# A change to a kernel

A Trainium2 kernel in Tile. Each change is traced through the code before it is run; then its result is given, and at the end why.

## The inputs

From the reference program:

~~~python
D_MODEL = 1024
BATCH = 1
SEQ = 512
DEPTH = 2
N_EVEN = (DEPTH + 1) // 2
N_ODD = DEPTH // 2
EPS = 1e-6
ROPE_THETA = 10000.0
Q_BLOCK = 128
MLA_HEADS = 8
MLA_Q_LORA = 384
MLA_KV_LORA = 256
MLA_NOPE = 64
MLA_ROPE = 32
MLA_V = 64
DIFF_HEADS = 4
DIFF_HD = 64
DIFF_V = 2 * DIFF_HD
A_IN = MLA_Q_LORA + MLA_KV_LORA + MLA_ROPE + 2 * DIFF_HEADS * 2 * DIFF_HD + DIFF_HEADS * DIFF_V
A_MIX = MLA_HEADS * MLA_V + DIFF_HEADS * DIFF_V
SSM_HEADS = 8
SSM_HEADDIM = 64
SSM_INNER = SSM_HEADS * SSM_HEADDIM
SSM_GROUPS = 2
SSM_STATE = 128
SSM_CONV = 4
SSM_CHUNK = 128
SSM_CONV_DIM = SSM_INNER + 2 * SSM_GROUPS * SSM_STATE
HG_HEADS = 4
HG_EXPAND = 128
HG_VDIM = 128
HG_KDIM_TOTAL = HG_HEADS * HG_EXPAND
HG_WIDTH = HG_HEADS * HG_VDIM
HG_CHUNK = 64
S_IN = SSM_INNER + SSM_CONV_DIM + SSM_HEADS + 2 * HG_KDIM_TOTAL + 2 * HG_WIDTH
S_MIX = SSM_INNER + HG_WIDTH
D_FF = -(-8 * D_MODEL // (3 * 256)) * 256
kernel_name = 'hybrid_mla_diffattn_ssd_hgrn2_block'
~~~

The reference program's inputs, by name, type and shape:

~~~text
x: float32 [1, 512, 1024]
norm_mix: float32 [2, 1024]
norm_ffn: float32 [2, 1024]
norm_final: float32 [1024]
a_w_in: float32 [1, 1024, 2208]
a_q_norm: float32 [1, 384]
a_w_uq: float32 [1, 384, 768]
a_kv_norm: float32 [1, 256]
a_w_ukv: float32 [1, 256, 1024]
a_lq1: float32 [1, 64]
a_lk1: float32 [1, 64]
a_lq2: float32 [1, 64]
a_lk2: float32 [1, 64]
a_subln: float32 [1, 128]
a_w_out: float32 [1, 1024, 1024]
s_w_in: float32 [1, 1024, 3592]
s_conv_w: float32 [1, 4, 1024]
s_conv_b: float32 [1, 1024]
s_dt_bias: float32 [1, 8]
s_a_log: float32 [1, 8]
s_d: float32 [1, 8]
s_norm: float32 [1, 512]
h_g_norm: float32 [1, 128]
h_lower_bound: float32 [2, 512]
s_w_out: float32 [1, 1024, 1024]
ffn_gate: float32 [2, 1024, 2816]
ffn_up: float32 [2, 1024, 2816]
ffn_down: float32 [2, 2816, 1024]
~~~

## The kernel

This version passes the check below. Parts that the changes do not touch are left out, as marked.

~~~python
import math
from contextlib import ExitStack
import numpy as np
import concourse.bass as bass
import concourse.tile as tile
from concourse import mybir
F32 = mybir.dt.float32
F32R = mybir.dt.float32r
BF16 = mybir.dt.bfloat16
U8 = mybir.dt.uint8
AF = mybir.ActivationFunctionType
ALU = mybir.AluOpType
AX = mybir.AxisListType
P = 128
D = 1024
T = 512
KD = D // P
NB = T // P
DFF = 2816
MFF = DFF // P
HFF = MFF // 2
EPS = 1e-6
NEG = -3.0e38
LEVELS = [1, 2, 4, 8, 16, 32, 64]
HALVES = [(i + 16) % 32 for i in range(32)]
TURNED = [32 * (i // 16 % 2) + 16 * (i // 32) + i % 16 for i in range(64)]
C_NMIX, C_NFFN, C_NFIN = 0, 16, 32
C_QN, C_KVN, C_CW, C_CB = 40, 43, 45, 77
C_SN, C_GN, C_SUB, C_LB = 85, 89, 90, 91
C_LQ, C_DTB, C_ALOG, C_SD = 99, 355, 363, 371
NPAR = 379
R0, R1 = 8, 12
W0 = 5
PA = 1
SQ = 2, 6
SK = 2, 0
PT = 2
PL = 16, 72
KP = 4
Z0, Z1 = 3, 9
F_D, F_M = 1100, 1200
H0 = 30
H1 = 5
H2 = 520
H3 = 650
H4 = 2500
NL = 6
NP = 5
NQ = 5200
FO = 0, 2, 1
HC = lambda nc: nc.scalar.copy
NSLOT, NTMP, NRAW, NSPL = 37, 10, 4, 8
K_ID, K_ONE, K_TRI, K_MQ, K_MS = 0, 128, 256, 384, 512
K_SEL = 640
K_LV = K_SEL + 1024
K_QE = K_LV + 8 * 128
K_QO = K_QE + T
K_KC = K_QO + T
K_KS = K_KC + T
K_DC = K_KS + T
K_DS = K_DC + T
NCON = K_DS + T
def constants():
# ... lines 64 to 77 left out
    def rope(dim):
        inv = (1.0 / (np.float32(10000.0) ** (np.arange(0, dim, 2, dtype=np.float32) / np.float32(dim)))).astype(np.float32)
        ang = np.arange(T, dtype=np.float32)[:, None] * inv[None, :]
        ang = np.concatenate([ang, ang], axis=-1).astype(np.float32)
        sgn = np.where(np.arange(dim) < dim // 2, -1.0, 1.0).astype(np.float32)
        return np.cos(ang).T, np.sin(ang).T * sgn[:, None]
# ... lines 84 to 90 left out
    c[:, K_KC : K_KC + T] = np.tile(cr, (4, 1))
    c[:, K_KS : K_KS + T] = np.tile(sr, (4, 1))
    cd, sd = rope(64)
    c[:, K_DC : K_DC + T] = np.tile(cd[TURNED], (2, 1))
    c[:, K_DS : K_DS + T] = np.tile(sd[TURNED], (2, 1))
    return c
def weave(main, fill):
    a = b = 0.0
    held = None
    def advance():
        nonlocal b, held
        if held is not None and not held():
            return False
        held = None
# ... lines 105 to 109 left out
        else:
            b = math.inf
        return True
    for step in main:
        if callable(step):
            while not step():
                assert advance() and b < math.inf
        else:
            a += step
            while b < a and advance():
                pass
    while b < math.inf:
        assert advance()
def merge(starts, cost):
    t = 0
    live = list(starts)
    while live:
        for item in list(live):
            if t < item[0]:
                continue
            for step in item[1]:
                if not callable(step):
                    break
                yield step
# ... lines 134 to 138 left out
def hooked(gen, hooks):
    for n, step in enumerate(gen):
        if n in hooks:
            hooks[n]()
        yield step
def begun(gen, n, cost):
    for _ in range(n):
        next(gen)
        yield cost
def drain(gen):
    for _ in gen:
        pass
class Build:
    def __init__(self, nc, tc, a, ctx, dbg=None):
        self.nc, self.tc, self.a, self.dbg = nc, tc, a, dbg
        pool = lambda name, **k: ctx.enter_context(tc.tile_pool(name=name, bufs=1, **k))
# ... lines 155 to 171 left out
    def name(self, s):
        self.n += 1
        return f"{s}_{self.n}"
    def slot(self, s="t", dt=F32):
        return self.sp.tile([P, T], dt, name=self.name(s), tag="slot", bufs=NSLOT)
    def tmp(self, s="u", dt=F32):
        return self.sp.tile([P, T], dt, name=self.name(s), tag="tmp", bufs=NTMP)
    def small(self, n, s="v", rows=P, bufs=2):
        t = self.mp.tile([P, n], F32, name=self.name(s), tag=f"s_{s}", bufs=1 if n == 32 else bufs)
        return t if rows == P else t[0:rows]
    def keep(self, n, s, dt=F32, rows=P):
        t = self.cp.tile([P, n], dt, name=s, tag=s)
        return t if rows == P else t[0:rows]
    def tables(self):
        self.tc.keep_in_program_order(self.nc.scalar.preload_act_table_set("natural_log_exp_and_others"))
    def bank(self, tag):
        return self.pp.tile([P, T], F32, name=self.name(tag), tag=tag, bufs={"mm": 3, "at": 4, "o": 1}[tag])
    def tap(self, name, ap):
        if self.dbg is not None and name in self.dbg:
            self.nc.sync.dma_start(out=self.dbg[name], in_=ap)
# ... lines 192 to 212 left out
    def ffn_order(self, l):
        a, o = self.a, []
        for half in range(2):
            o += [(f"gu{l}", half * HFF + m, a["w_gu"][l, half * HFF + m], 2 * D, 512) for m in range(HFF)]
            o += [(f"dn{l}", half * KD + m, a["w_down"][l, half, m], HFF * P, 512) for m in range(KD)]
        return o
    def fetch(self, upto):
        while self.fetched < min(upto, len(self.groups)):
            src = self.groups[self.fetched]
            n = src.shape[1]
            raw = self.wp.tile([P, D], F32, name=self.name("wr"), tag="wr", bufs=NRAW)[:, 0:n]
            self.nc.sync.dma_start(out=raw, in_=src)
            self.raw[self.fetched] = raw
            self.fetched += 1
    def cut_one(self):
# ... lines 228 to 231 left out
        hi = self.wp.tile([P, 512], F32R, name=self.name("wh"), tag="wh", bufs=NSPL)[:, 0 : e - c]
        lo = self.wp.tile([P, 512], F32R, name=self.name("wl"), tag="wl", bufs=NSPL)[:, 0 : e - c]
# ... lines 234 to 250 left out
    def tick(self, now):
        self.ticks += 1
        for item in [i for i in self.waiting if i[0] <= self.ticks]:
            self.waiting.remove(item)
            item[1]()
        if self.cut < min(self.spent + NSPL, len(self.pieces)) and (self.ticks % 2 or self.cut < now + 4):
            self.cut_one()
    def defer(self, n, f):
        self.waiting.append((self.ticks + n, f))
    def piece(self, p):
        while self.cut <= p:
            self.cut_one()
        return self.have[p]
    def use(self, p):
        while self.spent < p:
            del self.have[self.spent]
            self.spent += 1
    def weights(self, key, c):
        return self.chunks[key, c]
    def mm3(self, out, lh, ll, rh, rl, start, stop):
        mm = self.nc.tensor.matmul
        mm(out, lh, rh, start=start, stop=False)
        mm(out, lh, rl, start=False, stop=False)
        mm(out, ll, rh, start=False, stop=stop)
    def featmajor(self, ps, w, tile, ah, al, ks=None):
# ... lines 276 to 292 left out
    def tokmajor(self, ps, w, ah, al, b):
        n = len(ah)
        blk = slice(b * P, (b + 1) * P)
        for k in range(n):
            p = w[0] + k
            hi, lo = self.piece(p)
            self.mm3(ps, ah[k][:, blk], al[k][:, blk], hi, lo, k == 0, k == n - 1)
            if b == NB - 1:
                self.use(p + 1)
            self.tick(p)
            yield 650
    def tokmajor4(self, key, ah, al, evac):
        w = self.weights(key, 0)
        for b in range(NB):
            ps = self.bank("mm")
            yield from self.tokmajor(ps, w, ah, al, b)
            evac(b, ps)
    def first_tiles(self, w, then, now=None, before=None):
        pa, pb = self.bank("mm"), self.bank("mm")
        most, last = range(KD - 1), range(KD - 1, KD)
# ... lines 313 to 316 left out
        row = self.xp.tile([P, T], F32, name=self.name("row"), tag="row")
# ... lines 318 to 324 left out
        def go():
            rest()
            then(pa, pb, row)
        self.defer(W0, go)
        return row
    def root(self, r, v, ln, f=1.0):
        nc = self.nc
        nc.scalar.activation(out=ln, in_=v, func=AF.Ln, scale=f)
        nc.scalar.activation(out=r, in_=ln, func=AF.Exp, scale=-0.5)
        nc.vector.tensor_tensor(out=ln, in0=r, in1=r, op=ALU.mult)
        nc.vector.scalar_tensor_tensor(out=ln, in0=ln, scalar=-0.5 * f, in1=v, op0=ALU.mult, op1=ALU.mult)
        nc.vector.scalar_tensor_tensor(out=r, in0=ln, scalar=1.5, in1=r, op0=ALU.add, op1=ALU.mult)
    def rstd(self, acc, n, out, pre=None, post=None, by=1.0):
        nc = self.nc
        stt = nc.vector.scalar_tensor_tensor
        hi, lo = self.tmp("acch", F32R), self.tmp("accl", F32R)
        self.split(hi, lo, acc)
        def rest():
            ps = self.bank("at")
            nc.tensor.matmul(ps, self.onesr, hi, start=True, stop=False)
            nc.tensor.matmul(ps, self.onesr, lo, start=False, stop=True)
            r, u, v = acc, out, ps
            if pre is not None:
                v = self.tmp("rv")
                nc.vector.tensor_tensor(out=v, in0=ps, in1=pre, op=ALU.mult)
            nc.scalar.activation(out=r, in_=v, func=AF.Ln, scale=1.0 / n, bias=self.eps)
            nc.scalar.activation(out=r, in_=r, func=AF.Exp, scale=-0.5)
            stt(out=u, in0=r, scalar=-0.5 / n, in1=r, op0=ALU.mult, op1=ALU.mult)
            stt(out=u, in0=v, scalar=n * EPS, in1=u, op0=ALU.add, op1=ALU.mult)
            stt(out=out, in0=u, scalar=1.5, in1=r, op0=ALU.add, op1=ALU.mult)
            if post is not None:
                stt(out=out, in0=out, scalar=by, in1=post, op0=ALU.mult, op1=ALU.mult)
        return rest
    def tokens(self, row):
        nc = self.nc
        t, r = self.tmp("dg"), self.small(4, "rs", bufs=4)
        split = lambda ap: ap.rearrange("p (b t) -> p b t", b=NB)
        nc.vector.tensor_tensor(out=split(t), in0=split(row), in1=self.ident.unsqueeze(1).broadcast_to([P, NB, P]), op=ALU.mult)
        nc.vector.tensor_reduce(out=r, in_=split(t), axis=AX.X, op=ALU.add)
        return r
    def split(self, hi, lo, src, scale=None):
        nc = self.nc
        if scale is None:
            nc.scalar.copy(out=hi, in_=src)
            nc.vector.tensor_tensor(out=lo, in0=src, in1=hi.bitcast(F32), op=ALU.subtract)
        else:
            nc.scalar.activation(out=hi, in_=src, func=AF.Identity, scale=scale)
            nc.vector.scalar_tensor_tensor(out=lo, in0=src, scalar=scale, in1=hi.bitcast(F32), op0=ALU.mult, op1=ALU.subtract)
    def square_into(self, acc, src, first, fast=False):
        nc = self.nc
        if first and fast:
            nc.gpsimd.tensor_tensor(out=acc, in0=src, in1=src, op=ALU.mult)
        elif first:
            nc.scalar.activation(out=acc, in_=src, func=AF.Square)
        else:
            t = self.tmp("sq")
            nc.scalar.activation(out=t, in_=src, func=AF.Square)
            (nc.vector if fast else nc.gpsimd).tensor_tensor(out=acc, in0=acc, in1=t, op=ALU.add)
    def norm_start(self, wcol):
        self.wcol = wcol
        self.acc = self.xp.tile([P, T], F32, name=self.name("acc"), tag="acc")
        if wcol == C_NFIN:
            self.xw = self.xp.tile([P, KD, T], F32, name="xw", tag="xh")
            return
        self.xh = self.xp.tile([P, KD, T], F32R, name=self.name("xh"), tag="xh")
        self.xl = self.xp.tile([P, KD, T], F32R, name=self.name("xl"), tag="xl")
        self.ah = [self.xh[:, k, :] for k in range(KD)]
        self.al = [self.xl[:, k, :] for k in range(KD)]
    def norm_step(self, k, squares=True):
        x = self.x[:, k, :]
        w = self.par[:, self.wcol + k : self.wcol + k + 1]
        if self.wcol != C_NFIN:
            self.split(self.ah[k], self.al[k], x, w)
        if self.wcol == C_NMIX and not squares:
            return
        self.square_into(self.acc, x, k == 0)
        if self.wcol == C_NFIN:
            self.nc.scalar.mul(out=self.xw[:, k, :], in_=x, mul=w)
    def setup(self):
# ... lines 404 to 406 left out
        self.x = self.xp.tile([P, KD, T], F32, name="x", tag="x")
# ... lines 408 to 415 left out
        self.ident = self.con[:, K_ID : K_ID + P]
        self.ones = self.con[:, K_ONE : K_ONE + P]
        self.onesr = self.keep(P, "onesr", F32R)
        self.eps = self.keep(1, "eps")
        nc.gpsimd.tensor_copy(out=self.onesr, in_=self.ones)
        nc.gpsimd.memset(self.eps, EPS)
        self.tri = self.con[:, K_TRI : K_TRI + P]
    def masks(self):
        nc = self.nc
        nc.sync.dma_start(out=self.par[:, C_LQ:], in_=self.a["par"][:, C_LQ:])
        masks = self.table(K_MQ, 256)
        self.identb = self.keep(P, "identb", BF16)
        self.mqb = self.keep(P, "mqb", BF16)
        self.msb = self.keep(T, "msb", BF16)
        nc.gpsimd.tensor_copy(out=self.identb, in_=self.ident)
        nc.gpsimd.tensor_copy(out=self.mqb, in_=masks[:, 0:P])
        nc.gpsimd.tensor_copy(out=self.msb.rearrange("p (c l) -> p c l", c=4), in_=masks[:, P : 2 * P].unsqueeze(1).broadcast_to([P, 4, P]))
    def table(self, col, n=T, rows=P):
        t = self.tmp("tab")
        self.nc.sync.dma_start(out=t[0:rows, 0:n], in_=self.a["con"][0:rows, col : col + n])
        return t
    def attention_layer(self):
        self.k, self.q, self.dqk = {}, {}, {}
        self.dtab = []
        def first(pa, pb, row):
            self.r0 = self.tokens(row)
            for col in (K_DC, K_DS):
                t, o = self.table(col), self.slot("dtab")
                self.nc.gpsimd.tensor_tensor(out=o, in0=t, in1=row, op=ALU.mult)
                self.dtab.append(o)
        def turn(pa, pb):
            self.rotary(0, 0, pa)
            self.rotary(0, 1, pb)
        def squares():
            for k in range(KD):
                self.square_into(self.acc, self.x[:, k, :], k == 0, k == 0 or k > KP)
        self.row0 = self.first_tiles(self.weights("dqk", 0), first, turn, squares)
        self.masks()
        self.dv = [self.slot("dv") for _ in range(4)]
        drain(self.tokmajor4("dv", self.ah, self.al, lambda b, ps: self.nc.scalar.activation(out=self.dv[b], in_=ps, func=AF.Identity, scale=self.r0[:, b : b + 1])))
        self.dh, self.dl, self.mh, self.ml = [], [], [], []
        def main():
            yield from self.diff_attention()
            del self.dv
            yield from self.latent_attention()
        def fill():
            yield from self.diff_projections()
            yield from self.latent_projections()
            yield from self.keys(1)
            yield from self.queries(1)
            for c in (0, 1):
                yield lambda: len(self.dh) >= 2 * c + 2
                yield from self.out_part("out0", c, KD, self.dh[2 * c : 2 * c + 2], self.dl[2 * c : 2 * c + 2])
            yield lambda: len(self.mh) >= 2
            yield from self.out_part("out0", 2, KD, self.mh[0:2], self.ml[0:2])
# ... lines 471 to 473 left out
    def rotary(self, h, c, ps):
        nc = self.nc
        u, sw, o = self.tmp("du"), self.tmp("dsw"), self.tmp("dqk")
        nc.scalar.activation(out=u, in_=ps, func=AF.Identity, scale=1.0 if c else 64.0 ** -0.5)
        nc.vector.stream_shuffle(out=sw, in_=u, mask=HALVES)
        a, b = slice(0, 64), slice(64, P)
        def turn():
            nc.vector.tensor_tensor(out=o, in0=u, in1=self.dtab[0], op=ALU.mult)
            nc.vector.tensor_tensor(out=sw, in0=sw, in1=self.dtab[1], op=ALU.mult)
            if c:
                self.dqk[h, 1] = self.slot("dk")
                nc.gpsimd.tensor_tensor(out=self.dqk[h, 1], in0=o, in1=sw, op=ALU.add)
            else:
                nc.gpsimd.tensor_tensor(out=o, in0=o, in1=sw, op=ALU.add)
        def parts():
            if c == 0:
                t0, t1 = self.slot("dq0"), self.slot("dq1")
                nc.gpsimd.memset(t0[b], 0.0)
                nc.gpsimd.memset(t1[a], 0.0)
                nc.scalar.copy(out=t0[a], in_=o[a])
                nc.scalar.copy(out=t1[b], in_=o[b])
                self.dqk[h, 0] = t0, t1
        self.defer(R0, turn)
        self.defer(R1, parts)
    def diff_projections(self):
        for h in range(1, 4):
            w = self.weights("dqk", h)
            for c in (0, 1):
                ps = self.bank("mm")
                yield from self.featmajor(ps, w, c, self.ah, self.al)
                self.rotary(h, c, ps)
    def latent_projections(self):
        nc, par = self.nc, self.par
        cqh, cql = [self.slot("cqh", F32R) for _ in range(3)], [self.slot("cql", F32R) for _ in range(3)]
        ckh, ckl = [self.slot("ckh", F32R) for _ in range(2)], [self.slot("ckl", F32R) for _ in range(2)]
        accq, acck, kr = self.slot("accq"), self.slot("acck"), self.slot("kr")
        self.ck, self.cq = (ckh, ckl), (cqh, cql)
        self.v = [[self.slot("v")[:, 0:384].rearrange("p (g t f) -> p g t f", t=3, f=64) for _ in range(2)] for _ in range(4)]
        for b in range(NB):
            for j in range(2):
                nc.gpsimd.memset(self.v[b][j][:, :, 1, :], 0.0)
        own = {}
        def scale_kv():
            own["sq"] = self.slot("r0sq")
            nc.gpsimd.tensor_tensor(out=own["sq"], in0=self.row0, in1=self.row0, op=ALU.mult)
            self.rowk = self.slot("rowk")
            own["restk"] = self.rstd(acck, 256, self.rowk, own["sq"], self.row0)
        def spread_kv():
            own["restk"]()
            own["sk"] = self.tokens(self.rowk)
            self.kpe, sh = self.slot("kpe"), self.tmp("sh")
            kc, ks = self.table(K_KC), self.table(K_KS)
            nc.vector.stream_shuffle(out=sh, in_=kr, mask=HALVES)
            nc.gpsimd.tensor_tensor(out=kc, in0=kc, in1=kr, op=ALU.mult)
            nc.vector.tensor_tensor(out=ks, in0=ks, in1=sh, op=ALU.mult)
            nc.vector.tensor_tensor(out=kc, in0=kc, in1=ks, op=ALU.add)
            nc.vector.tensor_tensor(out=self.kpe, in0=kc, in1=self.row0, op=ALU.mult)
        def scale_q():
            own["rowq"] = self.slot("rowq")
            own["restq"] = self.rstd(accq, 384, own["rowq"], own["sq"], self.row0, 96.0 ** -0.5)
        def spread_q():
            own["restq"]()
            self.qtab = []
            for col in (K_QE, K_QO):
                t, q = self.table(col), self.slot("qtab")
                nc.gpsimd.tensor_tensor(out=q, in0=t, in1=own["rowq"], op=ALU.mult)
                self.qtab.append(q)
        hooks = {3 + SK[0] // 8: {SK[0] % 8: scale_kv}, 4 + SK[1] // 8: {SK[1] % 8: spread_kv}}
        for c in range(3):
            w = self.weights("lat", c)
            for j in (2 * c, 2 * c + 1):
                ps = self.bank("mm")
                yield from hooked(self.featmajor(ps, w, j % 2, self.ah, self.al), hooks.get(j, {}))
                if j == 0:
                    low = self.tmp("krl")
                    nc.scalar.copy(out=low[0:64], in_=ps[64:P])
                    nc.vector.tensor_tensor(out=kr[0:64], in0=low[0:64], in1=ps[0:64], op=ALU.add)
                    nc.scalar.copy(out=kr[64:P], in_=kr[0:64])
                elif j < 3:
                    self.square_into(acck, ps, j == 1)
                    self.split(ckh[j - 1], ckl[j - 1], ps, par[:, C_KVN + j - 1 : C_KVN + j])
                else:
                    self.square_into(accq, ps, j == 3)
                    self.split(cqh[j - 3], cql[j - 3], ps, par[:, C_QN + j - 3 : C_QN + j - 2])
        def values(b, ps):
            for j in range(2):
                src = ps[:, 256 * j : 256 * j + 256].rearrange("p (g t f) -> p g t f", g=2, t=2)
                nc.scalar.activation(out=self.v[b][j][:, :, 0::2, :], in_=src, func=AF.Identity, scale=own["sk"][:, b : b + 1])
        yield from hooked(
            self.tokmajor4("uv", ckh, ckl, values),
            {SQ[0]: scale_q, SQ[1]: spread_q},
        )
        yield from self.keys(0)
        yield from self.queries(0)
    def keys(self, c):
        nc = self.nc
        w, first = self.weights("uk", c), 4 * c
        for j in range(2):
            ps = self.bank("mm")
            yield from self.featmajor(ps, w, j, *self.ck)
            ka, kb = self.slot("k"), self.slot("k")
            nc.vector.tensor_tensor(out=ka[0:64], in0=ps[0:64], in1=self.rowk[0:64], op=ALU.mult)
            nc.vector.tensor_tensor(out=kb[64:128], in0=ps[64:128], in1=self.rowk[64:128], op=ALU.mult)
            nc.vector.tensor_copy(out=ka[64:128], in_=self.kpe[64:128])
            nc.vector.tensor_copy(out=kb[0:64], in_=self.kpe[0:64])
            self.k[first + 2 * j], self.k[first + 2 * j + 1] = ka, kb
    def queries(self, c):
        w = self.weights("uq", c)
        for j in range(4):
            h = 4 * c + j
            ps = self.bank("mm")
            yield from self.featmajor(ps, w, j, *self.cq)
            q = self.slot("q")
            self.nc.vector.tensor_tensor(out=q, in0=ps, in1=self.qtab[h % 2], op=ALU.mult)
            self.q[h] = q
    def scores(self, s, qb, k, i):
        nc = self.nc
        n = i * P
        if i:
            nc.tensor.matmul(s[:, 0:n], qb, k[:, 0:n], start=True, stop=True)
        nc.tensor.matmul(s[:, n : n + P], qb, k[:, n : n + P], start=True, stop=False)
        nc.tensor.matmul(s[:, n : n + P], self.identb, self.mqb, start=False, stop=True)
    def softmax(self, s, n, rsum):
        nc = self.nc
        nm = self.small(1, "nm", bufs=8)
        nc.vector.tensor_reduce(out=nm, in_=s[:, 0:n], axis=AX.X, op=ALU.max, negate=True)
        pt = self.tmp("p")
        nc.scalar.activation(out=pt[:, 0:n], in_=s[:, 0:n], func=AF.Exp, bias=nm, accum_out=rsum)
        return pt
    def transposed(self, pt, i):
        nc = self.nc
        n = (i + 1) * P
        tp = self.bank("at")
        for j in range(i + 1):
            nc.tensor.transpose(tp[:, j * P : (j + 1) * P], pt[:, j * P : (j + 1) * P], self.ident)
        pT = self.tmp("pT")
        if i % PT:
            nc.scalar.copy(out=pT[:, 0:n], in_=tp[:, 0:n])
        else:
            nc.vector.tensor_copy(out=pT[:, 0:n], in_=tp[:, 0:n])
        return pT
    def to_features(self, ot, hi, lo, scale=None):
        tp = self.bank("at")
        for b in range(NB):
            self.nc.tensor.transpose(tp[:, b * P : (b + 1) * P], ot[:, b * P : (b + 1) * P], self.ident)
        self.split(hi, lo, tp, scale)
    def diff_attention(self):
        nc, par = self.nc, self.par
        lam = self.small(1, "lam")
        ex = self.small(2, "ex")
        for j in range(2):
            t = self.small(64, "lq")
            nc.vector.tensor_tensor(out=t, in0=par[:, C_LQ + 128 * j : C_LQ + 128 * j + 64], in1=par[:, C_LQ + 128 * j + 64 : C_LQ + 128 * j + 128], op=ALU.mult)
            nc.vector.tensor_reduce(out=ex[:, j : j + 1], in_=t, axis=AX.X, op=ALU.add)
        nc.scalar.activation(out=ex, in_=ex, func=AF.Exp)
        nc.vector.tensor_tensor(out=lam, in0=ex[:, 1:2], in1=ex[:, 0:1], op=ALU.subtract)
        lam_init = 0.8 - 0.6 * math.exp(-0.3 * 0)
        nlam = self.keep(1, "nlam")
        nc.vector.tensor_scalar(out=nlam, in0=lam, scalar1=-lam_init, scalar2=None, op0=ALU.add)
        sub = self.keep(1, "sub")
        nc.vector.tensor_scalar(out=sub, in0=par[:, C_SUB : C_SUB + 1], scalar1=1.0 - lam_init, scalar2=None, op0=ALU.mult)
        f = F_D
        last = None
        def head_end(h, oc):
            am, g, ss, ri, ln = (self.small(4, s) for s in ("dam", "dg", "dss", "dri", "ln"))
            nc.vector.tensor_reduce(out=am, in_=oc.rearrange("p (b d) -> p b d", b=4), axis=AX.X, op=ALU.max, apply_absolute_value=True)
            nc.vector.tensor_scalar(out=am, in0=am, scalar1=1.0, scalar2=None, op0=ALU.max)
            nc.vector.reciprocal(out=g, in_=am)
            nc.vector.tensor_scalar(out=am, in0=am, scalar1=2.0 ** -64, scalar2=1.0e18, op0=ALU.mult, op1=ALU.min)
            nc.vector.tensor_tensor(out=am, in0=am, in1=am, op=ALU.mult)
            v = self.small(4, "ms")
            nc.vector.tensor_tensor(out=v, in0=g, in1=g, op=ALU.mult)
            nc.vector.tensor_scalar(out=v, in0=v, scalar1=EPS, scalar2=None, op0=ALU.mult)
            yield
            junk = self.tmp("junk")
            for b in range(NB):
                bb = slice(b * P, (b + 1) * P)
                nc.scalar.activation(out=junk[:, bb], in_=oc[:, bb], func=AF.Square, scale=g[:, b : b + 1], accum_out=ss[:, b : b + 1])
            yield
            nc.vector.scalar_tensor_tensor(out=v, in0=ss, scalar=1.0 / P, in1=v, op0=ALU.mult, op1=ALU.add)
            self.root(ri, v, ln)
            nc.vector.tensor_tensor(out=am, in0=am, in1=ss, op=ALU.mult)
            nc.vector.scalar_tensor_tensor(out=am, in0=am, scalar=1.0, in1=g, op0=ALU.is_lt, op1=ALU.mult)
            nc.vector.tensor_tensor(out=ri, in0=ri, in1=am, op=ALU.mult)
            ot = self.tmp("ot")
            nc.vector.tensor_tensor(
                out=ot.rearrange("p (b d) -> p b d", b=4),
                in0=oc.rearrange("p (b d) -> p b d", b=4),
                in1=ri.unsqueeze(2).broadcast_to([P, 4, P]),
                op=ALU.mult,
            )
            yield
            dh, dl = self.slot("dh", F32R), self.slot("dl", F32R)
            self.to_features(ot, dh, dl, sub)
            self.dh.append(dh)
            self.dl.append(dl)
        end = iter(())
        prev = None
        for t in range(17):
            h, i = divmod(t, NB)
            n = (i + 1) * P
            if t < 16:
                if i == 0:
                    yield lambda: (h, 0) in self.dqk and (h, 1) in self.dqk
                rs, ri = self.small(2, "rs2", bufs=4), self.small(2, "ri2", bufs=4)
                pts = []
                def score(c):
                    s = self.bank("at")
                    mm = nc.tensor.matmul
                    mm(s[:, 0:n], self.dqk[h, 0][c][:, i * P : n], self.dqk[h, 1][:, 0:n], start=True, stop=False)
                    mm(s[:, i * P : n], self.identb, self.mqb, start=False, stop=True)
                    pts.append(self.softmax(s, n, rs[:, c : c + 1]))
                score(0)
                yield f
            if prev is not None:
                pv, ph, pi = prev
                pT = self.transposed(pv, pi)
            if t < 16:
                score(1)
            next(end, None)
            yield f
            if prev is not None:
                if pi == 0:
                    ops = self.bank("o")
                for j in range(pi + 1):
                    nc.tensor.matmul(ops[:, pi * P : pi * P + P], pT[:, j * P : (j + 1) * P], self.dv[j][:, ph * P : (ph + 1) * P], start=j == 0, stop=j == pi)
                if pi == 3:
                    oc = self.tmp("oc")
                    nc.scalar.copy(out=oc, in_=ops)
                    del self.dqk[ph, 0], self.dqk[ph, 1]
            yield f
            if t < 16:
                nc.vector.reciprocal(out=ri, in_=rs)
                nc.vector.tensor_tensor(out=ri[:, 1:2], in0=ri[:, 1:2], in1=nlam, op=ALU.mult)
                if i % 2 == PA:
                    nc.scalar.mul(out=pts[1][:, 0:n], in_=pts[1][:, 0:n], mul=ri[:, 1:2])
                else:
                    nc.vector.tensor_scalar(out=pts[1][:, 0:n], in0=pts[1][:, 0:n], scalar1=ri[:, 1:2], scalar2=None, op0=ALU.mult)
                nc.vector.scalar_tensor_tensor(out=pts[0][:, 0:n], in0=pts[0][:, 0:n], scalar=ri[:, 0:1], in1=pts[1][:, 0:n], op0=ALU.mult, op1=ALU.add)
            next(end, None)
            if prev is not None and pi == 3:
                end = head_end(ph, oc)
                next(end)
            yield f
            if t < 16:
                prev = pts[0], h, i
        self.end = end
    def latent_attention(self):
        nc = self.nc
        f = F_M
        end = self.end
        lag = []
        for t in range(34):
            if t < 32:
                h, i = divmod(t, NB)
                n = (i + 1) * P
                if i == 0:
                    yield lambda: h in self.q and h in self.k
                    rs = self.small(4, "rsum")
                s = self.bank("at")
                self.scores(s, self.q[h][:, i * P : n], self.k[h], i)
                lag.append([self.softmax(s, n, rs[:, i : i + 1]), rs, h, i])
            next(end, None)
            yield f / 2
            if t >= 2:
                pT, _, vh, vi = lag.pop(0)
                if vh % 2 == vi == 0:
                    ops = self.bank("o")
                two = slice(vh % 2, vh % 2 + 2)
                for j in range(vi + 1):
                    nc.tensor.matmul(
                        ops[:, vi * P : vi * P + P],
                        self.v[j][vh // 4][:, vh // 2 % 2, two, :],
                        pT[:, j * P : (j + 1) * P],
                        start=vh % 2 == vi == j == 0,
                        stop=vh % 2 == 1 and j == vi,
                        skip_group_check=True,
                    )
                if vi == 3:
                    del self.q[vh], self.k[vh]
                    if vh % 2:
                        mh, ml = self.slot("mh", F32R), self.slot("ml", F32R)
                        self.split(mh, ml, ops)
                        self.mh.append(mh)
                        self.ml.append(ml)
            if 1 <= t < 33:
                e = lag[-2] if t < 32 else lag[-1]
                pt, rv, _, ei = e
                ri = self.small(1, "ri", bufs=4)
                nc.vector.reciprocal(out=ri, in_=rv[:, ei : ei + 1])
                pt = pt[:, 0 : (ei + 1) * P]
                if ei % 2:
                    nc.vector.tensor_scalar(out=pt, in0=pt, scalar1=ri, scalar2=None, op0=ALU.mult)
                else:
                    nc.scalar.mul(out=pt, in_=pt, mul=ri)
                e[0] = self.transposed(pt, ei)
            yield f / 2
        yield 3000
    def out_part(self, key, c, tiles, ah, al, last=False):
        nc = self.nc
        w = self.weights(key, c)
        for m in range(tiles):
            ps = self.bank("mm")
            yield from self.featmajor(ps, w, m, ah, al)
            x = self.x[:, (c * tiles + m) % KD, :]
            nc.vector.tensor_tensor(out=x, in0=x, in1=ps, op=ALU.add)
            if last:
                self.norm_step(m)
    def out_last(self, key, c, ah, al):
        w = self.weights(key, c)
        ahead = [self.bank("mm" if m < 3 else "at") for m in range(NL)]
        for m, ps in enumerate(ahead):
# ... lines 786 to 794 left out
    def ffn(self, l, wcol):
        nc = self.nc
        for half in range(2):
            hh, hl = [], []
            def gated(pg, pu, row):
                g, u = self.tmp("g"), self.tmp("uu")
                h, lo = self.slot("hh", F32R), self.slot("hl", F32R)
                nc.vector.tensor_tensor(out=g, in0=pg, in1=row, op=ALU.mult)
                nc.scalar.activation(out=g, in_=g, func=AF.Silu)
                nc.vector.tensor_tensor(out=u, in0=pu, in1=row, op=ALU.mult)
                nc.gpsimd.tensor_tensor(out=u, in0=u, in1=g, op=ALU.mult)
                nc.scalar.copy(out=h, in_=u)
                nc.gpsimd.tensor_tensor(out=lo, in0=u, in1=h.bitcast(F32), op=ALU.subtract)
                hh.append(h)
                hl.append(lo)
            for m in range(HFF):
                w = self.weights(f"gu{l}", half * HFF + m)
                if half == m == 0:
                    row = self.first_tiles(w, gated)
                    continue
                pg, pu = self.bank("mm"), self.bank("at" if half == 0 and m == 1 else "mm")
# ... lines 816 to 845 left out
    def conv_projections(self):
        nc, par = self.nc, self.par
        self.xbc = [self.slot("xbc") for _ in range(8)]
        def conv(m, ps, row):
            xp, ac = self.tmp("xp"), self.tmp("ac")
            nc.vector.tensor_tensor(out=xp, in0=ps, in1=row, op=ALU.mult)
            tap = lambda k: par[:, C_CW + 8 * k + m : C_CW + 8 * k + m + 1]
            nc.vector.tensor_scalar(out=ac, in0=xp, scalar1=tap(3), scalar2=None, op0=ALU.mult)
            for k in range(1, 4):
                nc.vector.scalar_tensor_tensor(out=ac[:, k:], in0=xp[:, : T - k], scalar=tap(3 - k), in1=ac[:, k:], op0=ALU.mult, op1=ALU.add)
            nc.scalar.activation(out=self.xbc[m], in_=ac, func=AF.Silu, bias=par[:, C_CB + m : C_CB + m + 1])
        def first(pa, pb, row):
            conv(0, pa, row)
            conv(1, pb, row)
            self.r1 = self.tokens(row)
        self.row1 = self.first_tiles(self.weights("xbc", 0), first)
        row = self.row1
# ... lines 863 to 866 left out
        ps = self.bank("mm")
# ... lines 868 to 870 left out
    def z_projection(self):
        nc = self.nc
        self.zs = [self.slot("zs") for _ in range(4)]
        yield from self.tokmajor4("z", self.ah, self.al, lambda b, ps: nc.scalar.activation(out=self.zs[b], in_=ps, func=AF.Silu, scale=self.r1[:, b : b + 1]))
    def recurrent_fill(self):
        nc = self.nc
        def hi(b, ps):
            t = self.slot("hi")
            nc.scalar.activation(out=t, in_=ps, func=AF.Identity, scale=self.r1[:, b : b + 1])
            self.hi[b] = t
        def forget(c):
            w = self.weights("hf", c)
            for j in (0, 1):
                ps, t = self.bank("mm"), self.slot("xf")
                yield from self.featmajor(ps, w, j, self.ah, self.al)
                nc.vector.tensor_tensor(out=t, in0=ps, in1=self.row1, op=ALU.mult)
                self.f[2 * c + j] = t
# ... lines 888 to 895 left out
    def gate_projection(self, key, out):
        nc = self.nc
        for c in range(2):
            w = self.weights(key, c)
            for j in (0, 1):
                ps, t = self.bank("mm"), out[2 * c + j]
                yield from self.featmajor(ps, w, j, self.ah, self.al)
                nc.vector.tensor_tensor(out=t, in0=ps, in1=self.row1, op=ALU.mult)
                nc.scalar.activation(out=t, in_=t, func=AF.Silu)
# ... lines 905 to 908 left out
        ps = self.bank("at")
# ... lines 910 to 922 left out
        nc.vector.reciprocal(out=s1, in_=s1)
# ... lines 924 to 938 left out
        ps = self.bank("at")
# ... lines 940 to 949 left out
        ps, pl = self.bank("at"), self.bank("at")
# ... lines 951 to 975 left out
            def cb():
                raw, sel = self.tmp("sel"), self.tmp("selr", F32R)
                nc.sync.dma_start(out=raw, in_=a["con"][:, K_SEL + g * T : K_SEL + (g + 1) * T])
                nc.vector.tensor_copy(out=sel, in_=raw)
                own["sel"], own["cb"] = sel, self.bank("o")
                for c in range(4):
                    nc.tensor.matmul(own["cb"][:, c * P : (c + 1) * P], bT[g][:, c * P : (c + 1) * P], cT[g][:, c * P : (c + 1) * P], start=True, stop=True)
                return 860
# ... lines 984 to 997 left out
            def inputs(c):
                ps = self.bank("at")
                for j in (0, 1):
                    nc.tensor.transpose(ps[:, j * P : (j + 1) * P], xsT[2 * g + j][:, c * P : (c + 1) * P], self.ident)
                u = self.tmp("u")
                xdts[c], xsks[c] = u[:, 0:256], u[:, 256:512]
                tt(out=h4(xdts[c]), in0=h4(ps[:, 0:256]), in1=per(dt, c), op=ALU.mult)
                tt(out=h4(xsks[c]), in0=h4(ps[:, 0:256]), in1=sd[:, hs], op=ALU.mult)
                if c < 3:
                    xds[c] = self.tmp("xd")[:, 0:256]
                    nc.gpsimd.tensor_tensor(out=h4(xds[c]), in0=h4(xdts[c]), in1=per(dec, c), op=ALU.mult)
                return 150
# ... lines 1010 to 1028 left out
            def outer(c):
                yo = self.bank("at")
                nc.tensor.matmul(yo[:, 0:256], cT[g][:, c * P : (c + 1) * P], prevs[c], start=True, stop=True)
                t = self.tmp("yo")[:, 0:256]
                tt(out=h4(t), in0=h4(yo[:, 0:256]), in1=per(eacs, c), op=ALU.mult)
                nc.gpsimd.tensor_tensor(out=ys[c], in0=ys[c], in1=t, op=ALU.add)
                return 430
            def norm(c):
                y = ys[c]
                nc.gpsimd.tensor_tensor(out=y, in0=y, in1=self.zs[c][:, g * 256 : g * 256 + 256], op=ALU.mult)
                ss, ri, v, ln = (self.small(1, s, bufs=4) for s in ("yss", "yri", "yv", "yln"))
                nc.scalar.activation(out=self.tmp("junk")[:, 0:256], in_=y, func=AF.Square, accum_out=ss)
                ts(out=v, in0=ss, scalar1=1.0 / 256, scalar2=EPS, op0=ALU.mult, op1=ALU.add)
                self.root(ri, v, ln)
                ts(out=y, in0=y, scalar1=ri, scalar2=None, op0=ALU.mult)
                return 300
            def result(j):
                ps = self.bank("at")
                for c in range(4):
                    nc.tensor.transpose(ps[:, c * P : (c + 1) * P], ys[c][:, j * P : (j + 1) * P], self.ident)
                yh, yl = self.slot("yh", F32R), self.slot("yl", F32R)
                self.split(yh, yl, ps, par[:, C_SN + 2 * g + j : C_SN + 2 * g + j + 1])
                self.yh.append(yh)
                self.yl.append(yl)
                return 230
# ... lines 1054 to 1063 left out
    def bounds(self):
# ... lines 1065 to 1076 left out
        nc.vector.reciprocal(out=lbm, in_=lbm)
# ... lines 1078 to 1089 left out
        self.lv = self.cp.tile([P, 8, P], U8, name="lv", tag="lv")
# ... lines 1091 to 1093 left out
    def hgrn_head(self, h):
# ... lines 1095 to 1097 left out
        lv = self.lv
# ... lines 1099 to 1116 left out
        late = []
        def keep(n, m, ps, part):
            def f():
                nc.vector.copy_predicated(
                    sc.rearrange("p (c b two m) -> p c b two m", c=4, two=2, m=m)[:, :, :, part, :],
                    lv[:, n, 0:64].rearrange("p (b m) -> p b m", m=m).unsqueeze(1).broadcast_to([P, 4, 64 // m, m]),
                    ps.rearrange("p c (b m) -> p c b m", m=m),
                )
            late.append(f)
# ... lines 1126 to 1131 left out
        at = lambda m: T - 2 * T // m
        E, mv = self.tmp("E"), self.tmp("mv")
        nc.scalar.activation(out=E, in_=G, func=AF.Exp)
        nc.scalar.copy(out=chunk(mv)[:, :, 0:64], in_=chunk(q)[:, :, 1::2])
# ... lines 1136 to 1144 left out
        nc.scalar.copy(out=bl(ks, 1)[:, :, 1, 0], in_=bl(k, 1)[:, :, 1, 0])
        tt(out=bl(qs, 1)[:, :, 0, 0], in0=bl(q, 1)[:, :, 0, 0], in1=bl(E, 1)[:, :, 0, 0], op=ALU.mult)
        tt(out=bl(qs, 1)[:, :, 1, 0], in0=bl(q, 1)[:, :, 1, 0], in1=F[:, 0:256], op=ALU.mult)
        nc.scalar.copy(out=chunk(mv)[:, :, 64:128].rearrange("p c (b m) -> p c b m", m=2), in_=bl(qs, 2)[:, :, 1, :].rearrange("p (c b) m -> p c b m", c=4))
# ... lines 1149 to 1185 left out
        ps, kt = self.bank("at"), self.tmp("kt")
        for c in range(3):
            nc.tensor.transpose(ps[:, c * P : (c + 1) * P], kd[:, c * P : (c + 1) * P], self.ident)
        nc.scalar.copy(out=kt[:, 0:384], in_=ps[:, 0:384])
# ... lines 1190 to 1194 left out
        ps, st = self.bank("at"), self.slot("st")
# ... lines 1196 to 1222 left out
        nc.scalar.copy(out=oh, in_=os_)
# ... lines 1224 to 1227 left out
    def finish(self, w, hh, hl):
# ... lines 1229 to 1233 left out
        sq, out = self.tmp("sq"), self.xp.tile([P, KD, T], F32, name="y", tag="xl")
        def products(c, ps, ks):
            h = halves[c]
            for j in ks:
                hi, lo = self.piece(w[0] + j // 4)
                o = j % 4 * P
                self.mm3(ps[:, h], hi[:, o : o + P], lo[:, o : o + P], hh[j][:, h], hl[j][:, h], j == 0, j == HFF - 1)
        def squares(c, ps):
            h = halves[c]
            x = self.x[:, k, h]
            tt(out=x, in0=x, in1=ps[:, h], op=ALU.add)
            nc.scalar.activation(out=sq[:, h], in_=x, func=AF.Square)
            nc.scalar.mul(out=self.xw[:, k, h], in_=x, mul=wk)
        def scale(c, between):
            ss, v, r, ln = self.bank("at"), self.small(2, "fms"), self.small(2, "frs"), self.small(2, "fln")
            def sums(src, at):
                for b in range(2):
                    t = (2 * c + b) * P
                    nc.tensor.matmul(ss[:, at + b : at + b + 1], src[:, t : t + P], self.ones[:, 0:1], start=True, stop=True)
# ... lines 1253 to 1258 left out
            return r
        def spread(r, n):
            ps = [self.bank("at")[:, 0:256] for _ in range(n)]
            for t in ps:
                for b in range(2):
                    nc.tensor.matmul(t[:, b * P : (b + 1) * P], r[:, b : b + 1].broadcast_to([P, P]), self.ident, start=True, stop=True)
            return ps
        def results(c, ps, parts):
            h = halves[c]
            row = self.tmp("row")[:, 0:256]
            for n, (a, b, pool) in enumerate(parts):
                src = (row if pool else ps[0]).unsqueeze(1).broadcast_to([P, b - a, 256])
                (nc.gpsimd if pool else nc.vector).tensor_tensor(out=out[:, a:b, h], in0=self.xw[:, a:b, h], in1=src, op=ALU.mult)
                nc.sync.dma_start(out=self.a["out"][:, a:b, h], in_=out[:, a:b, h])
                if n == 0:
                    nc.scalar.copy(out=row, in_=ps[-1])
# ... lines 1275 to 1298 left out
def layout(inp):
    f = lambda name: np.asarray(inp[name])
    ktile = lambda w: w.reshape(w.shape[0] // P, P, w.shape[1]).transpose(1, 0, 2)
    def chunks(w, n):
        k = ktile(w)
        t = k.reshape(P, k.shape[1], -1, P).transpose(2, 0, 1, 3)
        return np.concatenate([t[i :: n // P][:, :, None] for i in range(n // P)], axis=2).reshape(-1, P, k.shape[1] * n)
# ... lines 1306 to 1312 left out
    d["w_in0"] = chunks(np.concatenate([*[v[:, i : i + P] for i in range(0, 512, P) for v in (dq, dk)], np.tile(kr, (1, 4)), ckv, cq], axis=1), 256)
# ... lines 1314 to 1330 left out
    d["w_dt"] = chunks(np.tile(dt, (1, 16)), P)[0]
# ... lines 1332 to 1349 left out
def kernel(**inputs):
    import concourse.bacc as bacc
    from concourse.bass_utils import run_bass_kernel_spmd
    arrays = layout(inputs)
    nc = bacc.Bacc("TRN2", target_bir_lowering=False, num_devices=1)
    aps = {n: nc.dram_tensor(f"in_{n}_dram", v.shape, mybir.dt.from_np(v.dtype), kind="ExternalInput").ap() for n, v in arrays.items()}
    aps["out"] = nc.dram_tensor("out_0_dram", (P, KD, T), F32, kind="ExternalOutput").ap()
    with tile.TileContext(nc) as tc, ExitStack() as ctx:
        Build(nc, tc, aps, ctx).run()
    r = run_bass_kernel_spmd(nc, [{f"in_{n}_dram": v for n, v in arrays.items()}], core_ids=[0])
    out = r.results[0]["out_0_dram"]
    return np.ascontiguousarray(out.transpose(2, 1, 0)).reshape(1, T, D)
~~~

## The check

Each version is built for the chip and then run in the instruction-level simulator with its race detector on. The run must end, and the outputs must be finite and agree with the reference within bounds. A version can fail by a data race, a semaphore race, a deadlock, NaN or inf, wrong values, a read of memory that it has not written, or a refusal by the build. The simulator fills memory that was never written with NaN and refuses most reads of bytes that still belong to an earlier tile. Tile gives a tile its slot at its first write; tiles of one tag take their slots in the order in which the code first writes them, while other ready work may be reordered; a deadlock over slots is found when the kernel is built.

## Change 1, to the kernel above

~~~diff
--- before.py
+++ after.py
@@ -31,7 +31,6 @@
 NPAR = 379
 R0, R1 = 8, 12
 W0 = 5
-PA = 1
 SQ = 2, 6
 SK = 2, 0
 PT = 2
@@ -513,14 +512,27 @@
             for j in range(2):
                 nc.gpsimd.memset(self.v[b][j][:, :, 1, :], 0.0)
         own = {}
+        def scales(acc, n, by):
+            ps = self.bank("at")
+            for b in range(NB):
+                nc.tensor.matmul(ps[:, b : b + 1], acc[:, b * P : (b + 1) * P], self.ones[:, 0:1], start=True, stop=True)
+            v, r, ln = self.small(4, "lv"), self.small(4, "lr", bufs=4), self.small(4, "ll")
+            nc.vector.tensor_tensor(out=ln, in0=self.r0, in1=self.r0, op=ALU.mult)
+            nc.vector.tensor_tensor(out=v, in0=ps[:, 0:4], in1=ln, op=ALU.mult)
+            nc.vector.tensor_scalar(out=v, in0=v, scalar1=n * EPS, scalar2=None, op0=ALU.add)
+            self.root(r, v, ln, 1.0 / n)
+            nc.vector.scalar_tensor_tensor(out=r, in0=r, scalar=by, in1=self.r0, op0=ALU.mult, op1=ALU.mult)
+            return r
+        def spread(r, s):
+            ps, row = self.bank("at"), self.slot(s)
+            for b in range(NB):
+                nc.tensor.matmul(ps[:, b * P : (b + 1) * P], r[:, b : b + 1].broadcast_to([P, P]), self.ident, start=True, stop=True)
+            nc.scalar.copy(out=row, in_=ps)
+            return row
         def scale_kv():
-            own["sq"] = self.slot("r0sq")
-            nc.gpsimd.tensor_tensor(out=own["sq"], in0=self.row0, in1=self.row0, op=ALU.mult)
-            self.rowk = self.slot("rowk")
-            own["restk"] = self.rstd(acck, 256, self.rowk, own["sq"], self.row0)
+            own["sk"] = scales(acck, 256, 1.0)
         def spread_kv():
-            own["restk"]()
-            own["sk"] = self.tokens(self.rowk)
+            self.rowk = spread(own["sk"], "rowk")
             self.kpe, sh = self.slot("kpe"), self.tmp("sh")
             kc, ks = self.table(K_KC), self.table(K_KS)
             nc.vector.stream_shuffle(out=sh, in_=kr, mask=HALVES)
@@ -529,14 +541,13 @@
             nc.vector.tensor_tensor(out=kc, in0=kc, in1=ks, op=ALU.add)
             nc.vector.tensor_tensor(out=self.kpe, in0=kc, in1=self.row0, op=ALU.mult)
         def scale_q():
-            own["rowq"] = self.slot("rowq")
-            own["restq"] = self.rstd(accq, 384, own["rowq"], own["sq"], self.row0, 96.0 ** -0.5)
+            own["sq"] = scales(accq, 384, 96.0 ** -0.5)
         def spread_q():
-            own["restq"]()
+            rowq = spread(own["sq"], "rowq")
             self.qtab = []
             for col in (K_QE, K_QO):
                 t, q = self.table(col), self.slot("qtab")
-                nc.gpsimd.tensor_tensor(out=q, in0=t, in1=own["rowq"], op=ALU.mult)
+                nc.gpsimd.tensor_tensor(out=q, in0=t, in1=rowq, op=ALU.mult)
                 self.qtab.append(q)
         hooks = {3 + SK[0] // 8: {SK[0] % 8: scale_kv}, 4 + SK[1] // 8: {SK[1] % 8: spread_kv}}
         for c in range(3):
@@ -574,8 +585,8 @@
             ka, kb = self.slot("k"), self.slot("k")
             nc.vector.tensor_tensor(out=ka[0:64], in0=ps[0:64], in1=self.rowk[0:64], op=ALU.mult)
             nc.vector.tensor_tensor(out=kb[64:128], in0=ps[64:128], in1=self.rowk[64:128], op=ALU.mult)
-            nc.vector.tensor_copy(out=ka[64:128], in_=self.kpe[64:128])
-            nc.vector.tensor_copy(out=kb[0:64], in_=self.kpe[0:64])
+            nc.scalar.copy(out=ka[64:128], in_=self.kpe[64:128])
+            nc.scalar.copy(out=kb[0:64], in_=self.kpe[0:64])
             self.k[first + 2 * j], self.k[first + 2 * j + 1] = ka, kb
     def queries(self, c):
         w = self.weights("uq", c)
@@ -593,10 +604,12 @@
             nc.tensor.matmul(s[:, 0:n], qb, k[:, 0:n], start=True, stop=True)
         nc.tensor.matmul(s[:, n : n + P], qb, k[:, n : n + P], start=True, stop=False)
         nc.tensor.matmul(s[:, n : n + P], self.identb, self.mqb, start=False, stop=True)
-    def softmax(self, s, n, rsum):
+    def softmax(self, s, n, rsum, less=None):
         nc = self.nc
         nm = self.small(1, "nm", bufs=8)
         nc.vector.tensor_reduce(out=nm, in_=s[:, 0:n], axis=AX.X, op=ALU.max, negate=True)
+        if less is not None:
+            nc.scalar.activation(out=nm, in_=nm, func=AF.Identity, bias=less)
         pt = self.tmp("p")
         nc.scalar.activation(out=pt[:, 0:n], in_=s[:, 0:n], func=AF.Exp, bias=nm, accum_out=rsum)
         return pt
@@ -632,8 +645,10 @@
         nc.vector.tensor_scalar(out=nlam, in0=lam, scalar1=-lam_init, scalar2=None, op0=ALU.add)
         sub = self.keep(1, "sub")
         nc.vector.tensor_scalar(out=sub, in0=par[:, C_SUB : C_SUB + 1], scalar1=1.0 - lam_init, scalar2=None, op0=ALU.mult)
+        less = self.keep(1, "less")
+        nc.vector.tensor_tensor(out=less, in0=nlam, in1=nlam, op=ALU.mult)
+        nc.vector.tensor_scalar(out=less, in0=less, scalar1=1.0e38, scalar2=-math.log(T), op0=ALU.is_gt, op1=ALU.mult)
         f = F_D
-        last = None
         def head_end(h, oc):
             am, g, ss, ri, ln = (self.small(4, s) for s in ("dam", "dg", "dss", "dri", "ln"))
             nc.vector.tensor_reduce(out=am, in_=oc.rearrange("p (b d) -> p b d", b=4), axis=AX.X, op=ALU.max, apply_absolute_value=True)
@@ -675,14 +690,15 @@
             if t < 16:
                 if i == 0:
                     yield lambda: (h, 0) in self.dqk and (h, 1) in self.dqk
-                rs, ri = self.small(2, "rs2", bufs=4), self.small(2, "ri2", bufs=4)
+                    rs = self.small(4, "rsa"), self.small(4, "rsb")
+                ri = self.small(1, "ri2", bufs=4)
                 pts = []
                 def score(c):
                     s = self.bank("at")
                     mm = nc.tensor.matmul
                     mm(s[:, 0:n], self.dqk[h, 0][c][:, i * P : n], self.dqk[h, 1][:, 0:n], start=True, stop=False)
                     mm(s[:, i * P : n], self.identb, self.mqb, start=False, stop=True)
-                    pts.append(self.softmax(s, n, rs[:, c : c + 1]))
+                    pts.append(self.softmax(s, n, rs[c][:, i : i + 1], None if c else less))
                 score(0)
                 yield f
             if prev is not None:
@@ -698,25 +714,24 @@
                 for j in range(pi + 1):
                     nc.tensor.matmul(ops[:, pi * P : pi * P + P], pT[:, j * P : (j + 1) * P], self.dv[j][:, ph * P : (ph + 1) * P], start=j == 0, stop=j == pi)
                 if pi == 3:
-                    oc = self.tmp("oc")
-                    nc.scalar.copy(out=oc, in_=ops)
+                    oc, rn = self.tmp("oc"), self.small(4, "rn")
+                    nc.vector.reciprocal(out=rn, in_=prs)
+                    for b in range(NB):
+                        bb = slice(b * P, (b + 1) * P)
+                        nc.scalar.mul(out=oc[:, bb], in_=ops[:, bb], mul=rn[:, b : b + 1])
                     del self.dqk[ph, 0], self.dqk[ph, 1]
             yield f
             if t < 16:
-                nc.vector.reciprocal(out=ri, in_=rs)
-                nc.vector.tensor_tensor(out=ri[:, 1:2], in0=ri[:, 1:2], in1=nlam, op=ALU.mult)
-                if i % 2 == PA:
-                    nc.scalar.mul(out=pts[1][:, 0:n], in_=pts[1][:, 0:n], mul=ri[:, 1:2])
-                else:
-                    nc.vector.tensor_scalar(out=pts[1][:, 0:n], in0=pts[1][:, 0:n], scalar1=ri[:, 1:2], scalar2=None, op0=ALU.mult)
-                nc.vector.scalar_tensor_tensor(out=pts[0][:, 0:n], in0=pts[0][:, 0:n], scalar=ri[:, 0:1], in1=pts[1][:, 0:n], op0=ALU.mult, op1=ALU.add)
+                nc.vector.reciprocal(out=ri, in_=rs[1][:, i : i + 1])
+                nc.vector.scalar_tensor_tensor(out=ri, in0=ri, scalar=nlam, in1=rs[0][:, i : i + 1], op0=ALU.mult, op1=ALU.mult)
+                nc.vector.scalar_tensor_tensor(out=pts[0][:, 0:n], in0=pts[1][:, 0:n], scalar=ri, in1=pts[0][:, 0:n], op0=ALU.mult, op1=ALU.add)
             next(end, None)
             if prev is not None and pi == 3:
                 end = head_end(ph, oc)
                 next(end)
             yield f
             if t < 16:
-                prev = pts[0], h, i
+                prev, prs = (pts[0], h, i), rs[0]
         self.end = end
     def latent_attention(self):
         nc = self.nc
~~~

### Trace

1. The hunks in order.
 - PA is removed.
 - latent_projections gains `scales` (an "at" bank; tags s_lv, s_lr, s_ll) and `spread` (an "at" bank, one slot). scale_kv, spread_kv, scale_q and spread_q are rewritten, and the slots r0sq and the early rowk/rowq go.
 - keys: two copies move from VectorE to ScalarE.
 - softmax takes `less` and adds it to nm in place.
 - diff_attention: a kept [P,1] `less`; `last` is dropped; rs2 becomes rsa/rsb of 4 columns per head; ri2 has 1 column; ops is evacuated by four scaled muls with rn; the combination of pts is re-derived; prs carries rs[0].

2. Removed names. The printed uses of `PA` were only `if i % 2 == PA`, which is deleted. `last = None` had no reader in its function. own["restk"], own["restq"] and own["rowq"] have no reader left. `self.rowk` is still set in spread_kv before keys reads it. own["sq"] changes meaning, but its only reader is now spread_q, after scale_q (steps 2 and 6 of the "uv" generator). No stale name remains.

3. Mathematics of `scales`. acc is [features, T]. `nc.tensor.matmul(ps[:, b : b + 1], acc[:, b*P...], self.ones[:, 0:1])` contracts features, giving one sum per token of block b; b = 0..3 fills columns 0..3. v = sum·r0² + n·EPS. root with f = 1/n takes exp(-0.5·ln(v/n)), i.e. rsqrt(mean + EPS). Its Newton step is (1.5 - 0.5·(v/n)·r²)·r. The last line multiplies by `by` and r0. The old rstd computed the same from pre = row0², n·EPS, post = row0 and by. r0 is `tokens(row)`, so the token layouts match. The values agree.

4. Does starting four groups in one bank lose earlier columns? start clears bits over the whole bank × quadrants, not data, as the Trainium skill says on PSUM. Each group is a single matmul with start and stop, so nothing accumulates after a clear, and columns 0..3 hold their data when VectorE reads `ps[:, 0:4]`. The same holds in spread, with columns 0..127 up to 384..511 written before `nc.scalar.copy(out=row, in_=ps)` reads all 512.

5. Spread: the stationary operand is r[:, b] broadcast to [P,P] and the moving operand is ident, so out[m,n] = Σ_k r[k]·I[k,n] = r[n] on every partition: the row form that keys and qtab need. The operands are F32 in SBUF and the output F32 in PSUM; finish holds the same form of broadcast operand. For the one-column moving operand, finish has `self.ones[:, 0:1]`. Both are legal forms.

6. Are the accumulators complete at their hooks? hooks = {3: {2: scale_kv}, 4: {0: spread_kv}}. acck is written at j = 1 (Square) and j = 2 (GpSimd add); scale_kv is traced inside j = 3. accq is written at j = 3, 4, 5; scale_q comes in "uv", after the loop. Tile orders the matmul reads behind the GpSimd add. own["sk"] exists from j = 3, before `values`. self.r0 exists before dv is evacuated, since that lambda reads it. Tag rs has 4 buffers and one taker fewer now, so r0 keeps its place. Every read has its writer.

7. Bank and slot waits. Can "at" with 4 buffers lock? Each of scales and spread traces its matmuls and the reader of ps without a yield between, so no bank is held by untraced work. The three "mm" banks are separate, so an open featmajor group is untouched. The longest wait is on a preceding scores bank, whose softmax is already traced ahead of it. Slots: rowk and rowq are first written in spread, and r0sq is gone; tmps acch, accl, rv (both calls) and dg (the kv call) vanish. Pressure on "slot" and "tmp" falls.

8. Small tags. s_lr has 4 buffers and two takers. s_lv and s_ll have 2, and every reader is traced inside the call. s_lv belongs to the small pool while `lv` is a cp tile of another tag. The cost is some 14 × 32 bytes plus 32, less four rs2 places: about 350 bytes a partition. The total cannot be formed from the printed lines, and the growth is small.

9. keys: ka[0:64] is written by VectorE and ka[64:128] by ScalarE from kpe[64:128]. The partition halves are disjoint, start at 0 and 64, and input and output lie on the same lanes. The q·k matmul reads the whole tile, and Tile adds waits for both engines. Closed.

10. softmax with less. nm = -max, then Identity with bias less, then Exp with bias nm. The write and reads of nm are ordered by Tile. less = (nlam² > 1e38)·(-ln 512): for ordinary nlam this is -0 and nothing changes. For |nlam| above 1e19 the first map shrinks by 512, which cancels in the quotient. nlam² could become inf only beyond about 1.8e19; the comparison then gives 1, a finite result. 1e38 fits fp32. `less` is written before head 0's score. No NaN arises.

11. Combination. Old: P0/rs0 + nlam·P1/rs1. New: ri = (1/rs1)·nlam·rs0; pts0 = pts1·ri + pts0; after the value product, oc = ops·(1/rs0). Equal. In-place `out=pts[0]`, `in1=pts[0]` has the same pattern, and both tensors start at partition 0. Scalars nlam and ri are [P,1] F32.

12. Indices by hand. t = 0: h = 0, i = 0; rs = rsa, rsb; score(0) writes rsa[:,0], score(1) rsb[:,0]; at the end prev = (.,0,0), prs = rsa. t = 1..3 fill columns 1..3. t = 4: rs becomes the second rsa at its top, but prs is still head 0's rsa; pi = 3, so rn = 1/prs with all four columns written. ops column block b holds query block b, matching rn[:, b]. Only at the end of t = 4 does prs move to head 1. t = 16: no new rs, prs is head 3's, pi = 3; correct.

13. Do two rsa buffers suffice? Head 2's rsa is first written at t = 8, and head 0's last read is at t = 4. Those reads wait on nothing from t = 8. s_rsb likewise is read within its step. ri2: 4 buffers, one per t, consumed in the same t. rn: 2 buffers, one per head. No cycle.

14. "o" has one bank: ops of head h is read by four ScalarE muls at t = 4(h+1), and the next ops is first written at t = 4(h+1)+1. Tile orders both. oc is fully written, 4 × 128 columns, before head_end reads it. ScalarE reads of PSUM with a [P,1] multiplier from SBUF are allowed.

15. Activation functions: Ln, Exp, Square, Identity and Copy were already used in this phase; the build places any load an activation needs. This cannot change values.

16. Left-out lines (advance, weave, run, featmajor, first_tiles) are not judged. The riskiest new access is rn reading prs across the head change at t = 4, closed by `prev, prs = (pts[0], h, i), rs[0]` at the step's end and by s_rsa's two buffers. Nothing found fails; the forecast is a pass, the residual risk being slot order or space in unseen parts.

Verdict before the run: it passes the check (chance of passing: 84 in 100).

### Result

The version produced NaN or inf.

~~~text
NonfiniteError: less_450 has 128 nonfinite elements, 100%
~~~

## Trying a fix

The message names `less`: 128 nonfinite elements are all of a [P,1] tile. `less` has two writes. The second, `is_gt` then a product with -math.log(T), can only give -0 or -6.24, so the first, `nlam` times `nlam`, is the fault. It overflows once |nlam| passes about 1.8e19, and `nlam` itself, not named, is finite. Step 10 saw this inf but dismissed it because the comparison turns it into 1; the check refuses the stored inf before that. The likely input therefore has a very large lambda. The repair must give the threshold a finite measure of |nlam|: max(-nlam, nlam) against 1e19, the root of 1e38. Dropping `less` would let the product with `rs[0]`, up to 512, overflow instead. The other new products multiply by `nlam` once and are bounded.

~~~diff
--- before.py
+++ after.py
@@ -647,6 +647,6 @@
         nc.vector.tensor_scalar(out=sub, in0=par[:, C_SUB : C_SUB + 1], scalar1=1.0 - lam_init, scalar2=None, op0=ALU.mult)
         less = self.keep(1, "less")
-        nc.vector.tensor_tensor(out=less, in0=nlam, in1=nlam, op=ALU.mult)
-        nc.vector.tensor_scalar(out=less, in0=less, scalar1=1.0e38, scalar2=-math.log(T), op0=ALU.is_gt, op1=ALU.mult)
+        nc.vector.scalar_tensor_tensor(out=less, in0=nlam, scalar=-1.0, in1=nlam, op0=ALU.mult, op1=ALU.max)
+        nc.vector.tensor_scalar(out=less, in0=less, scalar1=1.0e19, scalar2=-math.log(T), op0=ALU.is_gt, op1=ALU.mult)
         f = F_D
         def head_end(h, oc):
~~~

The absolute value is finite whenever `nlam` is, so both writes of `less` are finite. For a large lambda the first sum lies between 1/512 and about 1, so `ri` stays within |nlam| and `rn` within about 512. Instruction count and space do not change. The remaining risk is a fault that the early stop hid, such as an overflow in the value product, a tolerance, or slot order in left-out parts; the bounds make a pass likely. Chance of passing: 86 in 100.

The patched version passed the check.

The run confirms the patch: every output passed, and nothing hidden behind the stop appeared (the patched version was not run on a chip). It removes the stored inf, since both writes of `less` stay finite for any finite `nlam`. The switch stays at |nlam| of 1e19, apart from rounding, so the shift should be the one intended before. Since the old compare should turn inf into that same shift, the later values should be the same with and without the patch: it quiets the check rather than mending a wrong result. No overlap or part of the change is given up, and the printed lines show no other place to mend.

## Why change 1 failed

The rule comes from the check's own terms and fp32 arithmetic: a nonfinite value on the way fails the version, even where a later instruction would make it finite. Before the change, nothing squared `nlam`: it was only multiplied by the reciprocal of a softmax sum, at most about 1.

With inf, the compare should still give the intended finite shift, so the later values need not be wrong; the failing version was not run on a chip.

The trace in hindsight. Step 10 went wrong. It wrote that "nlam² could become inf only beyond about 1.8e19; the comparison then gives 1, a finite result" and closed with "No NaN arises." It judged the value after the comparison, though the check lists NaN or inf as a failure of its own and the square is written to `less` by an instruction of its own.

It also did not ask how far beyond 1e19 an input may go: the threshold `scalar1=1.0e38` on a square shows that such inputs are expected, and 1.8e19 lies less than a factor of two beyond. `head_end`, with `2.0 ** -64` and `op1=ALU.min` at `1.0e18` before its own square, shows the same care against huge values in the passing code.

Step 16 named `rn` reading `prs` as the riskiest access; the message does not concern it. The index and buffer counts in steps 12 and 13 hold, and the patched version keeps those lines.

To carry over. When a change computes with values that may be huge, check every instruction's output against the fp32 limit, a square taken only for a test included, since this check rejects inf on the way even if the next compare makes it finite.
